# A change to a kernel

A Trainium2 kernel in raw Bass. Each change is traced through the code before it is run; then its result is given, and at the end why.

## The inputs

From the reference program:

~~~python
D_MODEL = 1024
BATCH = 1
SEQ = 512
DEPTH = 1
SSM_HEADS = 16
SSM_HEAD_DIM = 64
SSM_D_INNER = SSM_HEADS * SSM_HEAD_DIM
SSM_GROUPS = 2
SSM_STATE = 128
SSM_CONV_DIM = SSM_D_INNER + 2 * SSM_GROUPS * SSM_STATE
GDN_HEADS = 8
GDN_HEAD_K = 128
GDN_HEAD_V = 128
GDN_K_DIM = GDN_HEADS * GDN_HEAD_K
GDN_V_DIM = GDN_HEADS * GDN_HEAD_V
GDN_QKV_DIM = 2 * GDN_K_DIM + GDN_V_DIM
CONV_K = 4
CHUNK = 64
FFN_HIDDEN = -(-8 * D_MODEL // (3 * 256)) * 256
EPS = 1e-6
IN_SPLIT_SIZES = (SSM_D_INNER, SSM_CONV_DIM, SSM_HEADS,
                  GDN_QKV_DIM, GDN_V_DIM, GDN_HEADS, GDN_HEADS,
                  D_MODEL, D_MODEL)
IN_DIM = sum(IN_SPLIT_SIZES)
IN_SPLIT_IDX = tuple(int(i) for i in np.cumsum(IN_SPLIT_SIZES)[:-1])
_first_inputs = first_inputs
_narrow_inputs = first_inputs
HEAD_DIM = 64
RWKV_HEADS = 8
D_RWKV = RWKV_HEADS * HEAD_DIM
DECAY_LORA = 64
ICLR_LORA = 64
DECAY_SCALE = 0.606531
GN_EPS = 64e-5
ATT_HEADS = 8
D_ATT = ATT_HEADS * HEAD_DIM
def setup_inputs(seed=0):
    out = dict(first_inputs(seed))
    for name, value in second_inputs(seed + 1).items():
        if name != "x":
            out[name + "_2"] = value
    for name, value in third_inputs(seed + 2).items():
        if name != "x":
            out[name + "_3"] = value
    return out
def setup_inputs(seed=0):
    import zlib
    import numpy as np
    out = dict(_drawn_inputs(seed))
    spreads = {}
    factors = {'ssm_d': 3.338,
     'norm_w_2': 2.877,
     'w0_2': 3.382,
     'w_up_2': 3.684,
     'a0_2': 3.372,
     'a_up_2': 7.892,
     'k_k_2': 7.904,
     'r_k_2': 3.453,
     'gn_w_2': 6.388,
     'gn_b_2': 6.539,
     'q_gain_2': 8.0,
     'k_gain_2': 8.0,
     'w_b_out_2': 2.73,
     'ffn1_norm_3': 3.192,
     'mix_norm_3': 3.055,
     'a_ln_gain_3': 8.0,
     'a_ln_bias_3': 8.0,
     'a_b_s_3': 3.826,
     'b_q_norm_3': 6.55,
     'b_k_norm_3': 7.897,
     'b_lambda_q1_3': 64.0,
     'b_lambda_q2_3': 200.0,
     'b_lambda_k2_3': 8.0,
     'b_subln_3': 13.289,
     'ffn2_norm_3': 3.156}
    for name, (base, spread) in spreads.items():
        noise = np.random.default_rng([zlib.crc32(name.encode()), seed]).standard_normal(out[name].shape)
        drawn = base * np.exp(spread * noise) if base else spread * noise
        out[name] = __import__('jax').numpy.asarray(drawn.astype(out[name].dtype))
    for name, factor in factors.items():
        out[name] = (out[name] * factor).astype(out[name].dtype)
    return out
~~~

## The kernel

This version passes the check below. Parts that the changes do not touch are left out, as marked.

~~~python
import itertools
import math
from collections import namedtuple
import numpy as np
import concourse.bass as bass
from concourse import mybir
from contextlib import ExitStack
F32 = mybir.dt.float32
F32R = mybir.dt.float32r
I32 = mybir.dt.int32
ALU = mybir.AluOpType
ACT = mybir.ActivationFunctionType
AX = mybir.AxisListType
MUL, ADD, SUB, MAX, MIN = ALU.mult, ALU.add, ALU.subtract, ALU.max, ALU.min
# ... lines 15 to 18 left out
def constants():
# ... lines 20 to 44 left out
    inv = np.float32(500000.0) ** (-np.arange(0, 16, 2, dtype=np.float32) / np.float32(16))
    w = np.zeros((128, 1), np.float32)
    for b in (0, 8, 64, 72):
        w[b:b + 8, 0] = inv
    c["freq"] = w
    at, n = {}, 0
    for k, v in c.items():
        at[k] = (n, n + v.shape[1])
# ... lines 53 to 65 left out
WTS = {
# ... lines 67 to 69 left out
    "ada": (24, 8, 128), "pa": (17, 8, 128), "qkv2": (12, 8, 128), "gb": (4, 8, 128), "iq": (4, 8, 128),
# ... lines 71 to 79 left out
        self.sem, self.n, self.when, self.table = sem, 0, {}, None
    def begin(self):
        self.table, self.when, self.n = self.when if self.when else None, {}, 0
    def up(self, *event):
        self.n += 1
        if event:
            self.when[event] = self.n
        return self.sem, 1
    def now(self):
        return self.sem, self.n
    def at(self, *event):
        if self.table is None:
            return self.sem, 0
        return self.sem, self.table[event]
# ... lines 94 to 102 left out
    def wait_ge(self, sem, value):
        if value > self.had.get(id(sem), 0):
            self.had[id(sem)] = value
            if self.eng is not None:
                self.eng.wait_ge(sem, value)
class Dry:
    def it(self, *a, **kw):
        return self
    matmul = transpose = activation = tensor_tensor = tensor_scalar = scalar_tensor_tensor = it
    tensor_copy = reciprocal = tensor_tensor_scan = tensor_tensor_reduce = tensor_reduce = it
# ... lines 113 to 118 stand in the diff
    return ap.rearrange("p (a i) -> p a i", a=8)
NCN = constants()[0].shape[1]
CAT = constants()[1]
NW, NH, NT = 3, 4, 72
CH, AHEAD = 2, 2
SQ = (69, 70, 71)
# ... lines 125 to 152 left out
PART = dict(b_out=("a_out", (43, 44)), p_gdn=("p_ssm", YG[0:2]), b_proj=("a_proj", (66, 67)))
YD = tuple(range(34, 42))
GROUP = dict(b_out=4, b_out2=4, b_proj2=4)
# ... lines 156 to 161 left out
Inversion = namedtuple("Inversion", "U L d e p bx by bz levels")
Duo = namedtuple("Duo", "X Y Z nw w8 r k v lw a c kk m W sq mat tok inv z rs y g rr")
Attention = namedtuple("Attention", "X Y Z nw parts col name jv jq jk gains v q k e et o")
GS, RP, AS, INV = {}, {}, {}, {}
for h in range(8):
# ... lines 167 to 170 left out
    INV["g", h] = Inversion(U=s.kb, L=s.q, d=s.d, e=s.e, p=s.p, bx=s.X, by=s.Y, bz=s.Z, levels=3)
for p in range(4):
    b, xyz = (RS0, RS1)[p % 2], ((2, 3, 4), (5, 6, 7))[p % 2]
    RP[p] = Duo(*xyz, f"gw{p % 2}", r=b, k=b + 1, v=b + 2, lw=b + 3, a=b + 4, c=b + 5, kk=b + 6, m=b + 7, W=b + 8,
                 sq=b + 16, mat=((b + 9, b + 9, b + 3, b + 5), (b + 10, b + 10, b + 8, b + 16)),
                 tok=(b + 13, b + 14, b + 15), inv=(b + 11, b + 12), z=b + 4, rs=b + 1, y=b + 2, g=b + 3, rr=b + 5,
                 w8=f"w8{p % 2}")
    for hh in range(2):
        INV["r", p, hh] = Inversion(U=b + 9 + hh, L=b + (3, 13)[hh], d=b + (5, 14)[hh], e=b + (8, 15)[hh], p=b + 11 + hh, bx=xyz[0], by=xyz[1],
                               bz=xyz[2], levels=2)
# ... lines 181 to 189 left out
SMALL = dict(qk=1, nw=16, cs=8, mod=24, gc=8, hm=8, omu=17, al=24, iw=32, mx=8, lam=4, gm=24, gw0=32, gw1=32,
             nb0=4, nb1=4, w80=8, w81=8, aw0=64, aw1=64, ac0=4, ac1=4)
SMALL.update({k: PAT[k][1] - PAT[k][0] for k in HALVES})
NORM_OF = dict.fromkeys(("s_z", "s_xbc", "small", "g_qkv", "g_z", "gate_s", "gate_g"), 0)
NORM_OF.update(ff_in=1, f1g=4, f1u=4, in3=5, f2g=6, f2u=6)
NORM_OF.update(dict.fromkeys(("pa", "qkv2", "gb", "iq", "ik", "iw", "gm"), 3))
TAG = dict(p_ssm="yssm", p_gdn="ygdn", p_gdn2="ygdn2", w_out="m1", ff_dn="hid0", a_out="yr", b_out="yd", b_out2="yd2", w_o="m2", f1d="hid1", a_proj="yg",
# ... lines 197 to 220 left out
def IXN(qb, h):
    return 8 * (qb - 1) + h
def rm_bank(q, hh, i):
    return (q.X, q.Z)[hh] if i == 0 else ((q.X, q.Y), (q.Z, q.X), (q.Y, q.Z))[i - 1][hh]
SEG = {k: [[(x[0], float(x[1:])) for x in part.split("|")] for part in v.split()] for k, v in dict(
# ... lines 226 to 233 stand in the diff
    ry1="p.86 v.69", ry2a="s.61", ry2="p.89", ry2n="v2.4", ry3p="p.9", ry3="v2.9", rg="s.63", ixp="s.6", ixw="p.25 v.2",
    ixs="p.6 s.49 v.59", ixt="v1.4", ax="s.6", ap="s.6", av="p.44 s.6", an0="p.87", an1="s1.24", an2="v5.8", an2p="p.44",
    an3="s.6", sa="p.6 v1.46 s1.1", sb="v1.06", sc="p.27 s.44", sd="p.6", dg="s.6 v.69", do_="v.69", frq="p.44 v2.4", fr="p.44 v2.4",
    ft1="s.6 v.5", ft1s="s.63", ft1p="p.9", ft2="v4.1", ft2r="s.63", ft3="v1.44", fc1="p.9", fc2="v3.0", fc3="p.9", fc4="v.74", gv="s.6", gu="s.6", gvt="p.44 s1.13",
    gn="v1.33 s.81", gnn="v2.4", gn2="v1.4", gs="p.88 v1.38").items()}
HOP, SLACK, AHEAD_IN_CHAIN = 0.2, 0.3, 6
EVACUATE = ("conv", "sz", "hz", "gate", "branch", "part", "sh", "ax", "ap", "dg", "gv", "gu", "ixp", "ixw", "ixs", "gvt", "gs")
# ... lines 241 to 246 left out
AFTER = {
    "xd": lambda f: [("conv2", "xbc", f)] + [("cb", 0) if f == 0 else ("st", 0, 2) if f == 4 else ("xd", f - 1)],
    "bt": lambda g: [("conv2", "xbc", 8 + g), ("xd", 7) if g else ("sums", 3)],
    "cb": lambda g: [("conv2", "xbc", 10 + g), ("bt", g)] + ([("cm", 3, 1)] if g else []),
# ... lines 251 to 253 left out
    "che": lambda F, hh: [("ch", F, hh)], "cm": lambda F, hh: [("che", F, hh), ("cb", F // 4)],
    "sy": lambda F: [("cm", F, 0), ("cm", F, 1), ("sz", F), ("st", F // 4, 2)],
    "sn1": lambda g, f: [("sy", 4 * g + f)],
    "sn1p": lambda g, f: [("sn1", g, f), ("sn3", 3) if g else ("sums", 4)],
    "hq": lambda h: [("conv2", "qkv", 3 * h + 1)] + ([("ho2", h - 2)] if h >= 2 else [("hu", 0)] * h),
    "hn": lambda h: [("hqs", h)] + ([("branch", "p_ssm", 7, "gate_s", 7, M1[7], None)] if h >= 6 else []),
    "hnp": lambda h: [("hn", h)], "hg": lambda h: [("hq", h)], "hn2": lambda h: [("hnp", h)], "hb": lambda h: [("hn2", h)],
    "hu": lambda h: [("hb", h), ("hg", h)], "hk": lambda h: [("conv2", "qkv", 3 * h + 2), ("in_", 2, "g", h)],
    "hs1": lambda h, c: [("hs3", h, c - 1)], "hs2": lambda h, c: [("hs1", h, c) if c else ("hk", h)], "hs3": lambda h, c: [("hs2", h, c)],
    "ho": lambda h, c: [("hs3", h, c)], "hon": lambda h: [("ho", h, 3)], "hos": lambda h: [("hon", h)],
    "ho2": lambda h: [("hos", h), ("hz", h)] + ([("branch", "p_ssm", 7, "gate_s", 7, M1[7], None)] if h >= 4 else []),
    "i0": lambda *v: [("rm", v[1], 0) if v[0] == "r" else ("hu", v[1])],
    "il": lambda n, *v: ([("ix", n - 1) + v, ("ip", n - 1) + v] if n else [("i0",) + v]) + other("il", n, v),
    "ix": lambda n, *v: [("il", n) + v] + other("ix", n, v), "iu": lambda n, *v: [("in_", n) + v],
    "ip": lambda n, *v: [("il", n) + v] + ([("ip", n - 1) + v] if n else []) + other("ip", n, v),
    "it": lambda *v: [("ip", 2) + v], "iq": lambda n, *v: [("im", n - 1) + v if n else ("il", 2) + v],
    "im": lambda n, *v: [("iq", n) + v] * (n < 2) + [("in_", n - 1) + v if n else ("ip", 2) + v],
    "in_": lambda n, *v: [("im", n) + v, ("iu", n - 1) + v if n else ("it",) + v],
# ... lines 272 to 276 left out
    "s1": lambda p, c: [("s4", p, c - 1) if c else ("rz", p)], "s2": lambda p, c: [("s1", p, c)], "s4": lambda p, c: [("s2", p, c)],
    "s3": lambda p, c: [("s2", p, c)], "rg": lambda p: [("sh", 13 + p, RP[p].g)], "ry3p": lambda p: [("ry2n", p)],
    "ry3": lambda p: [("ry3p", p), ("rg", p)],
    "pair": lambda tag, k: {"yr": [("ry3", k), ("ixs", 3, 7)], "yd": [("do_", k)], "yd2": [("do_", k + 2)],
                              "ygdn": [("ho2", k), ("branch", "p_ssm", 7, "gate_s", 7, M1[7], None)]
# ... lines 282 to 284 left out
    "ixw": lambda: [("ixp", "iw", 0)], "ixs": lambda qb, h: [("ixp", "iq", 3), ("ixw",)],
# ... lines 286 to 289 left out
    "sa": lambda qb, *u: [("sc", m, qb - 1) + u for m in range(2 if u[0] == "d" else 1)] if qb else [("an3",) + u] + [("fr", u[1]), ("frq", u[1])] * (u[0] == "f"),
    "sb": lambda m, qb, *u: [("sa", qb) + u],
    "sc": lambda m, qb, *u: [("sb", m, qb) + u], "sd": lambda qb, *u: [("sc", m, qb) + u for m in range(2 if u[0] == "d" else 1)],
# ... lines 293 to 305 left out
def room(name, j):
    if name == "s_z":
        return [("sy", j - 1)] if j else []
    if name == "g_z":
        return [("hs3", j, 3)]
# ... lines 311 to 320 left out
    if name == "qkv2":
        return [("pair", "yr", j % 4 + 2)] if j % 4 < 2 else [("ry3", 2), ("ry3", 3), ("branch", "a_out", 7, "gm", 7, M2[7], None)]
# ... lines 323 to 339 left out
def merge(chains, *fills):
    out, end, n = [], {}, [0] * len(fills)
    left = [list(c) for c in chains]
    now = dict(p=0.0, v=0.0, s=0.0, g=0.0)
# ... lines 344 to 384 left out
        if pick is not None and (inside is None or pick[5][0] not in OPENERS):
# ... lines 386 to 390 left out
        when = now["p"]
# ... lines 392 to 404 left out
def inversion(v, levels):
    out = [("i0",) + v]
    for lev in range(3):
        out += [("il", lev) + v] + ([("ix", lev) + v] if lev < 2 else []) + [("ip", lev) + v]
    out += [("iq", 0) + v, ("it",) + v]
    for n in range(levels):
        out += [("im", n) + v] + ([("iu", n - 1) + v] if n else []) + ([("iq", n + 1) + v] if n + 1 < min(levels, 2) else []) + [("in_", n) + v]
    return out
def gdn_head(h):
    out = [("hq", h), ("hqs", h), ("hg", h), ("hn", h), ("hnp", h), ("hn2", h), ("hb", h), ("hu", h)]
    out += inversion(("g", h), 3) + [("hk", h)]
    for c in range(4):
        out += ([("hs1", h, c)] if c else []) + [("hs2", h, c), ("hs3", h, c), ("ho", h, c)]
    return out + [("hon", h), tiles("g_z", h, ("hz", h)), ("hos", h), ("ho2", h)]
def rwkv_pair(p):
# ... lines 420 to 422 left out
    out += [("rt", p, i) for i in range(3)] + [("rm", p, i) for i in (1, 2, 3)] + [("rz", p)]
# ... lines 424 to 429 left out
def dsa_job(f):
    u = ("d", f)
    out = attention(u)
    for qb in range(4):
        out += [("sa", qb) + u] + [(kind, m, qb) + u for kind in ("sb", "sc") for m in range(2)] + [("sd", qb) + u]
    return out + [("do_", f), ("pair", "yd", f) if f < 2 else ("pair", "yd2", f - 2)]
def diff_head(h):
    u = ("f", h)
    out = attention(u) + [("fr", h)]
    for qb in range(4):
        out += [("sa", qb) + u, ("sb", 0, qb) + u, ("sc", 0, qb) + u, ("sd", qb) + u]
# ... lines 441 to 444 left out
def residual(name, n):
    out = []
    norms = () if n is None else (2, 3) if n == 2 else (n,)
    for j in range(8):
# ... lines 449 to 451 left out
        for m in norms:
            out += [("sq", m, j)] + ([("acc", m, j)] if 1 <= j <= 6 else [])
# ... lines 454 to 474 left out
def gated(name, gname, g0, x, m=None, gates=True):
    out = []
    for j in range(8):
        if gates:
            out += tiles(gname, g0 + j, ("gate", gname, g0 + j, x[j]))
        out += tiles(name, j, ("branch", name, j, gname, g0 + j, x[j], m and m[j]))
    return out
def followed(name, gname, g0, x, m, tag):
    out = []
    for j in range(8):
        out += tiles(name, j, ("branch", name, j, gname, g0 + j, x[j], m[j])) + [("pair", tag, j - 2)] * (j > 1)
# ... lines 486 to 489 left out
def order():
# ... lines 491 to 524 left out
    ix = [("ixw",)] + [("ixs", qb, h) for qb in range(1, 4) for h in range(8)]
# ... lines 526 to 563 left out
def order_of_panels(steps):
    panel = [panel_of(s[1], s[2], CH * s[3]) for s in steps if first_of_panel(s)]
    out, loads, done, n = [], [], 0, 0
    for s in steps:
        if first_of_panel(s):
            while done < min(n + 1 + AHEAD, len(panel)):
                out.append(("split", done))
# ... lines 571 to 573 left out
        if s[0] == "splits":
            while done < s[1]:
                out.append(("split", done))
# ... lines 577 to 584 left out
    bank, before, had, pool, n = {}, {}, {}, (0, 1), 0
# ... lines 586 to 598 left out
def turns(steps):
    banks, had, out = dict(i0=("by",), il=("bx",), ix=("bz",), ip=("by",), it=("bx",), im=("bz",), in_=("bx",), iu=("by",)), {}, {}
    for s in steps:
        if s[0] in banks:
            v = s[1:] if s[0] in ("i0", "it") else s[2:]
# ... lines 604 to 616 left out
def build(nc, D, out):
    with ExitStack() as stack:
# ... lines 619 to 622 left out
        CN, PC, X = sbuf("CN", [128, NCN]), sbuf("PC", [128, NPC]), sbuf("X", [128, 8, 512])
# ... lines 624 to 630 left out
        bank = [stack.enter_context(nc.psum_tensor(f"bank{i}", [128, 512], F32))[:, :] for i in range(8)]
# ... lines 632 to 636 left out
        parts = dict(nw=sr[:, 0:8], gw0=sr[:, 8:24], gw1=sr[:, 24:40])
        def t(i):
            return tile[i]
# ... lines 640 to 655 left out
        s_l = {k: semaphore(f"s_load_{k}") for k in ("up", "gmlp", "diff")}
        STAGES = PN, NM, CV, SU, SS, IV, GD, BR, FF, RS, PR, AD, IX, RW, GM, DF, HF, AT = [
            Stage(semaphore, k) for k in ("panel", "norm", "conv", "sums", "ssm", "invert", "delta", "branch", "ffn", "residual",
                                          "pair", "ada", "index", "rwkv", "gmlp", "diff", "halves", "attention")]
        def free(name, j):
            of = {"s_xbc": CV.dve, "g_qkv": CV.dve, "small": SU.act, "s_z": SS.dve, "g_z": GD.dve, "gate_s": BR.act,
                  "gate_g": BR.act, "gm": BR.act, "pa": RW.dve, "ixw": IX.dve, "gb": AT.dve, "qkv2": AT.act, "gvt": GM.act,
                  "gsp": GM.dve, "ixs": IX.act, "iq": IX.act, "ik": IX.act, "iw": IX.act}
# ... lines 664 to 742 left out
        def tensor(e, w):
# ... lines 744 to 791 left out
            def transpose4(b, x):
                for m in range(4):
                    i = e.transpose(b[:, m * 128:m * 128 + 128], x[:, m * 128:m * 128 + 128], C("ident"))
                return i
            def quad(b, l, x):
                for m in range(4):
# ... lines 798 to 803 stand in the diff
                    w.wait_ge(*NM.dve.at("acc", n, 6))
                    token_sum(bank[NB[n]], t(SA[n][0]), 1, True, False).then_inc(*NM.pe.up("sum", n, 6))
                else:
                    w.wait_ge(*NM.act.at("sq", n, 7))
                    token_sum(bank[NB[n]], t(SA[n][2]), 1, False, True).then_inc(*NM.pe.up("sum", n, 7))
            def rmsp(n):
# ... lines 810 to 844 left out
            def cb(g):
                w.wait_ge(*CV.dve.at("out", "xbc", 10 + g))
                w.wait_ge(*SS.act.at("bt", g))
                quad(bank[5], t(XS[8 + g]), t(XS[10 + g])).then_inc(*SS.pe.up("cb", g))
# ... lines 849 to 861 left out
            def sy(F):
# ... lines 863 to 866 left out
                w.wait_ge(*SS.dve.at("cm", F, 0))
                w.wait_ge(*SS.dve.at("cm", F, 1))
                w.wait_ge(*SS.pool.at("cm", F, 1))
                for c in range(4):
                    s = slice(c * 128, c * 128 + 128)
                    for hh in range(2):
                        q = slice(64 * hh, 64 * hh + 64)
                        i = e.matmul(Y[q, s], v3(t(XD[F]))[:, c, q], t(S_CH[F % 2][hh][0])[:, s], start=True, stop=(c == 0))
                    for hh in range(2 if c else 0):
                        q = slice(64 * hh, 64 * hh + 64)
# ... lines 877 to 879 left out
            def sn1p(g, f):
                w.wait_ge(*SS.act.at("sq", g, f))
# ... lines 882 to 887 left out
            def corner(b, l, x, k):
                for m in range(4):
                    s = m * 128
                    i = e.matmul(b[0:64, s + 64:s + 128], l[k:k + 64, s:s + 64], x[k:k + 64, s + 64:s + 128], start=True, stop=True)
                return i
            def turn(*step):
                for (kind, *a), b in TURN.get(step, ()):
                    if kind in ("i0", "it"):
                        w.wait_ge(*IV.act.at("L" if kind == "i0" else "pt", tuple(a)))
                    else:
                        n, v = a[0], tuple(a[1:])
                        w.wait_ge(*(IV.act.at({"il": "e", "iu": "u"}[kind], v, n) if kind in ("il", "iu") else
                                    IV.dve.at({"ix": "d", "ip": "p", "im": "y", "in_": "m"}[kind], v, n)))
            def i0(*v):
                V_ = INV[v]
                for x in u_ready(v):
                    w.wait_ge(*x)
                turn("i0", *v)
                transpose4(bank[V_.by], t(V_.U)).then_inc(*IV.pe.up("L", v))
            def il(lev, *v):
                V_ = INV[v]
                w.wait_ge(*IV.dve.at("p0", v) if lev == 0 else IV.dve.at("d", v, lev - 1))
# ... lines 910 to 916 stand in the diff
                turn("ix", lev, *v)
                transpose4(bank[V_.bz], t(V_.e)).then_inc(*IV.pe.up("et", v, lev))
            def ip(lev, *v):
                V_ = INV[v]
# ... lines 921 to 927 stand in the diff
                turn("it", *v)
                transpose4(bank[V_.bx], t(V_.p)).then_inc(*IV.pe.up("pt", v))
            def im(n, *v):
                V_ = INV[v]
                if n < 2:
# ... lines 933 to 946 stand in the diff
                w.wait_ge(*IV.dve.at("m", v, n))
                turn("iu", n, *v)
                transpose4(bank[V_.by], t(V_.p)).then_inc(*IV.pe.up("u", v, n))
            def hq(h):
                q = GS[h]
# ... lines 952 to 969 left out
            def hu(h):
                q = GS[h]
                w.wait_ge(*GD.dve.at("kb", h))
                quad(bank[q.Z], t(q.k), t(q.kb)).then_inc(*GD.pe.up("bU", h))
                quad(bank[q.Y], t(q.k), t(q.q)).then_inc(*GD.pe.up("bQ", h))
            def hk(h):
# ... lines 976 to 979 left out
            def hs1(h, c):
                q = GS[h]
                s = slice(c * 128, c * 128 + 128)
                w.wait_ge(*GD.dve.at("S", h, c - 1))
                e.matmul(bank[(q.X, q.Y)[c % 2]][:, 0:128], t(q.k)[:, s], t(q.q)[:, 128 * (c % 2):128 * (c % 2) + 128],
                         start=True, stop=True).then_inc(*GD.pe.up("kS", h, c))
            def hs2(h, c):
# ... lines 987 to 992 stand in the diff
                q = GS[h]
                s = slice(c * 128, c * 128 + 128)
                vn = t(q.kb)[:, 128 + 128 * (c % 2):256 + 128 * (c % 2)]
                w.wait_ge(*GD.act.at("vn", h, c))
                if c < 3:
# ... lines 998 to 1022 left out
            def ixs(qb, h):
                W_ = 128 * (qb + 1)
                q = slice(64 * (h % 2), 64 * (h % 2) + 64)
                w.wait_ge(*IX.act.at("got", "iq", h // 2))
# ... lines 1027 to 1030 left out
            def ru(p):
# ... lines 1032 to 1036 left out
                for i in range(2):
                    g = slice(64 * i, 64 * i + 64)
                    j = e.matmul(bank[(q.X, q.Y)[i]], t(UPW)[g, p * 128:p * 128 + 128], t(WD)[g, :], start=True, stop=True)
                j.then_inc(*RW.pe.up("up", p))
            def r1p(p):
                q = RP[p]
                w.wait_ge(*RW.act.at("sqk", p))
                token_sum(bank[q.X], t(q.sq), 2, True, True).then_inc(*RW.pe.up("sum", p))
# ... lines 1045 to 1052 left out
            def rm(p, i):
# ... lines 1054 to 1067 left out
                for m in range(4):
                    s = slice(m * 128, m * 128 + 128)
                    for hh in range(2):
                        g = slice(64 * hh, 64 * hh + 64)
# ... lines 1072 to 1079 left out
            def s1(p, c):
                q = RP[p]
                tl, sc = c // 2, slice(c * 64, c * 64 + 64)
                g = slice(64 * (c % 2), 64 * (c % 2) + 64)
                Zc = t(q.z)[:, 128 * (c % 2):128 * (c % 2) + 128]
                b = bank[q.X]
                w.wait_ge(*(RW.dve.at("z", p, c - 1) if c else RW.pool.at("rs", p)))
# ... lines 1087 to 1090 left out
                e.matmul(b[g, 0:128], t(q.kk)[:, sc], Zc, start=True, stop=False)
                for hh in range(2):
                    cs = slice(64 * hh, 64 * hh + 64)
                    i = e.matmul(b[g, cs], t(q.mat[hh][2])[:, sc], v3(t(q.tok[0]))[:, tl, cs], start=False, stop=(hh == 1))
                i.then_inc(*RW.pe.up("s1", p, c))
            def s2(p, c):
                q = RP[p]
                sc = slice(c * 64, c * 64 + 64)
# ... lines 1099 to 1106 stand in the diff
                tl = c // 2
                g = slice(64 * (c % 2), 64 * (c % 2) + 64)
                w.wait_ge(*RW.dve.at("nu", p, c))
                e.matmul(bank[q.Y][:, 0:128], v3(t(q.tok[1]))[g, tl, :], v3(t(q.tok[0]))[g, tl, :], start=True, stop=False)
                e.matmul(bank[q.Y][:, 0:128], v3(t(q.tok[2]))[g, tl, :], t(q.rs)[g, 128:256], start=False,
                         stop=True).then_inc(*RW.pe.up("s4", p, c))
            def s3(p, c):
                q = RP[p]
                tl, sc = c // 2, slice(c * 64, c * 64 + 64)
# ... lines 1116 to 1118 left out
                e.matmul(Y[:, sc], Zc, t(q.r)[:, sc], start=True, stop=False)
                for hh in range(2):
                    hs = slice(64 * hh, 64 * hh + 64)
                    e.matmul(Y[hs, sc], v3(t(q.tok[0]))[:, tl, hs], t(q.mat[hh][3])[:, sc], start=False, stop=False)
                for hh in range(2):
                    hs = slice(64 * hh, 64 * hh + 64)
                    i = e.matmul(Y[hs, sc], t(q.rs)[:, 128 + 64 * hh:192 + 64 * hh], t(q.mat[hh][1])[:, sc], start=False,
# ... lines 1126 to 1131 left out
            def ry2(p):
                q = RP[p]
                w.wait_ge(*RW.act.at("sqy", p))
                token_sum(bank[q.Y], t(q.sq), 2, True, True).then_inc(*RW.pe.up("ysum", p))
# ... lines 1136 to 1158 left out
            def sa(qb, *u):
# ... lines 1160 to 1168 left out
                for m in range(2):
                    hs = slice(64 * m, 64 * m + 64)
# ... lines 1171 to 1173 left out
            def sc(m, qb, *u):
# ... lines 1175 to 1180 left out
            def sd(qb, *u):
                q = AS[u]
                heads = ((0, slice(0, 64)), (1, slice(64, 128))) if u[0] == "d" else ((0, slice(0, 128)),)
# ... lines 1184 to 1212 left out
            def ft1p(h):
                q = AS["f", h]
                w.wait_ge(*DF.act.at("sq", h))
                e.matmul(bank[q.Y], C("ones"), t(q.e[0]), start=True, stop=True).then_inc(*DF.pe.up("sum", h))
            def fc1(h):
                q = AS["f", h]
                w.wait_ge(*DF.act.at("sq", h))
# ... lines 1220 to 1224 left out
            do = dict(dense=dense, nsum=nsum, rmsp=rmsp, scaled=scaled, sums=sums, xd=xd, bt=bt, cb=cb, st=st, ch=ch, sy=sy,
                      sn1p=sn1p, sn2p=sn2p, i0=i0, il=il, ix=ix, ip=ip, it=it, im=im, in_=in_, iu=iu, hq=hq, hnp=hnp, hg=hg,
                      hb=hb, hu=hu, hk=hk, hs1=hs1, hs2=hs2, hs3=hs3, hos=hos, ada2=ada2, ixw=ixw, ixs=ixs, ru=ru, r1p=r1p,
                      r2p=r2p, r3p=r3p, rm=rm, rt=rt, s1=s1, s2=s2, s4=s4, s3=s3, ry1=ry1, ry2=ry2, ry3p=ry3p, av=av,
                      an0=an0, an2p=an2p, sa=sa, sc=sc, sd=sd, gvt=gvt, gs=gs, frq=frq, fr=fr, ft1p=ft1p, fc1=fc1, fc3=fc3)
            for kind, *a in ORDER:
                if kind in do:
                    do[kind](*a)
        def vector(e, w):
# ... lines 1234 to 1253 left out
            def newton_parts(g, x, xc, y, v, hi, lo, part=None, limit=None):
# ... lines 1255 to 1280 left out
                e.tensor_tensor(lo, y, hi.bitcast(F32), SUB).then_inc(*g.up())
            def acc(n, k):
                w.wait_ge(*NM.act.at("sq", n, k))
# ... lines 1284 to 1306 left out
            def h(n, k):
# ... lines 1308 to 1316 left out
                if k and (k % 2 or n == 3):
                    w.wait_ge(*NM.act.at("hi", n, k - 1))
                    if n == 3:
                        e.scalar_tensor_tensor(out=r(2 * k - 1), in0=t(SQ[(k - 1) % 3]), scalar=small["mod"][:, k - 1:k],
                                               in1=r(2 * k - 2).bitcast(F32), op0=ADD, op1=SUB).then_inc(*NM.dve.up("lo", n, k - 1))
                    else:
                        e.tensor_tensor(r(2 * k - 1), t(SQ[(k - 1) % 3]), r(2 * k - 2).bitcast(F32),
                                        SUB).then_inc(*NM.dve.up("lo", n, k - 1))
            def xg(n, k):
                w.wait_ge(*NM.act.at("hi", n, k))
                e.scalar_tensor_tensor(out=r(2 * k + 1), in0=X[:, k, :], scalar=gain(n, k), in1=r(2 * k).bitcast(F32), op0=MUL,
                                       op1=SUB).then_inc(*NM.dve.up("lo", n, k))
# ... lines 1329 to 1332 left out
            def pair(tag, k):
                src, hi, lo = PAIR[tag]
                w.wait_ge(*PR.act.at("hi", tag, k))
                e.tensor_tensor(r(lo[k]), t(src[k]), r(hi[k]).bitcast(F32), SUB).then_inc(*PR.dve.up("lo", tag, k))
# ... lines 1337 to 1382 left out
            def sums(n):
# ... lines 1384 to 1398 left out
                if n == 2:
# ... lines 1400 to 1402 left out
                    after(e.tensor_scalar(u, u, 1.0, None, SUB))
# ... lines 1404 to 1414 left out
                if n == 3:
# ... lines 1416 to 1419 left out
                    e.tensor_tensor(end[:, :, 0:24], v24(bank[6][:, 0:96]), tm[:, :, 0:24], SUB).then_inc(*SU.dve.up("end"))
                if n == 4:
# ... lines 1422 to 1424 left out
                    after(e.tensor_tensor(r(K_CUM)[64:128], bank[4][0:64], r(K_CUM)[0:64].bitcast(F32), SUB), "rows")
# ... lines 1426 to 1471 left out
            def cm(F, hh):
# ... lines 1473 to 1475 left out
                e.tensor_tensor(m_, m_, t(S_CB), MUL).then_inc(*SS.dve.up("cm", F, hh))
# ... lines 1477 to 1495 left out
            def sn3(F):
                x = t(XS[F])
                w.wait_ge(*SS.pe.at("r", F // 4))
                w.wait_ge(*SS.act.at("sq", F // 4, F % 4))
                e.scalar_tensor_tensor(out=x, in0=x, scalar=P("ssm_norm_w", F), in1=bank[4], op0=MUL,
                                       op1=MUL).then_inc(*SS.dve.up("yn", F))
            def i0(*v):
                V_ = INV[v]
                w.wait_ge(*IV.act.at("L", v))
                e.tensor_tensor(v3(t(V_.e)), v3(t(V_.L)), C("l16").unsqueeze(1).broadcast_to([128, 4, 128]),
                                MUL).then_inc(*IV.dve.up("e0", v))
                w.wait_ge(*IV.pool.at("d", v))
                e.tensor_tensor(v3(t(V_.p)), C("ident").unsqueeze(1).broadcast_to([128, 4, 128]), v3(t(V_.d)),
                                SUB).then_inc(*IV.dve.up("p0", v))
            def ix(lev, *v):
                V_ = INV[v]
                w.wait_ge(*IV.pe.at("et", v, lev))
                e.tensor_copy(t(V_.d), bank[V_.bz]).then_inc(*IV.dve.up("d", v, lev))
            def ip(lev, *v):
                V_ = INV[v]
                w.wait_ge(*IV.pe.at("p", v, lev))
                e.tensor_tensor(t(V_.p), t(V_.p), bank[V_.by], ADD).then_inc(*IV.dve.up("p", v, lev))
            def im(n, *v):
                V_ = INV[v]
# ... lines 1520 to 1532 stand in the diff
                q = GS[h]
                n = small[q.nw]
                w.wait_ge(*GD.act.at("sqk", h))
                e.tensor_reduce(n[:, 0:4], v3(t(q.e)), AX.X, ADD).then_inc(*GD.dve.up())
                w.wait_ge(*GD.act.at("sqq", h))
# ... lines 1538 to 1550 left out
            def hg(h):
                q = GS[h]
                w.wait_ge(*GD.pe.at("bG", h))
                e.tensor_tensor(v3(t(q.dec)), v3(bank[q.X]), kcols(K_TM)[:, :, 16 + h:17 + h].broadcast_to([128, 4, 128]),
                                SUB).then_inc(*GD.dve.up())
# ... lines 1556 to 1565 left out
            def hu(h):
# ... lines 1567 to 1569 left out
                e.tensor_tensor(t(q.kb), bank[q.Z], t(q.dec), MUL).then_inc(*GD.dve.up("U", h))
                w.wait_ge(*GD.pe.at("bQ", h))
                e.tensor_tensor(t(q.dec), t(q.dec), bank[q.Y], MUL).then_inc(*GD.dve.up("qk", h))
            def hk(h):
# ... lines 1574 to 1588 left out
            def hs1(h, c):
                q = GS[h]
                s = slice(c * 128, c * 128 + 128)
# ... lines 1592 to 1596 left out
            def hs3(h, c):
# ... lines 1598 to 1609 left out
                    e.tensor_copy(Sn, b).then_inc(*GD.dve.up("S", h, c))
            def hon(h):
# ... lines 1612 to 1651 left out
            def branch(name, j, gname, gj, x, m):
# ... lines 1653 to 1752 left out
            def r3(p):
# ... lines 1754 to 1756 left out
                e.tensor_scalar(m, a, 1.0, half("k_a", p), SUB, MUL).then_inc(*RW.dve.up())
# ... lines 1758 to 1768 left out
            def r4(p):
# ... lines 1770 to 1774 left out
                e.tensor_tensor(lw, c, lw, SUB).then_inc(*RW.dve.up("lw", p))
# ... lines 1776 to 1793 left out
            def s2(p, c):
# ... lines 1795 to 1799 left out
                e.tensor_scalar(t(q.rs)[g, 128:256], bank[q.X][g, 128:256], -1.0, None, MUL).then_inc(*RW.dve.up("nu", p, c))
# ... lines 1801 to 1962 left out
            def lam():
# ... lines 1964 to 1971 left out
                e.tensor_tensor(c[:, 2:3], c[:, 1:2], c[:, 0:1], SUB).then_inc(*DF.dve.up())
                w.wait_ge(*DF.dve.now())
                e.tensor_scalar(c[:, 2:3], c[:, 2:3], LAM_INIT, None, SUB).then_inc(*DF.dve.up("lam"))
# ... lines 1975 to 2028 left out
            do = dict(acc=acc, rms2=rms2, rms=rms, h=h, xg=xg, xscale=xscale, pair=pair, ffg=ffg, ffs=ffs, ffu=ffu, res=res,
                      conv=conv, conv2=conv2, sums=sums, xd=xd, st0=st0, st=st, ch=ch, cb=cb, cm=cm, sz=sz, sy=sy, sn2=sn2,
                      sn3=sn3, i0=i0, ix=ix, ip=ip, im=im, in_=in_, hn=hn, hg=hg, hb=hb, hu=hu, hk=hk, hs1=hs1, hs3=hs3,
                      hon=hon, ho2=ho2, hz=hz, part=part, branch=branch, ada0=ada0, ada=ada, ada3=ada3, halves=halves,
# ... lines 2033 to 2038 left out
        def scalar(e, w):
            def split(q):
# ... lines 2041 to 2047 left out
            def sq(n, k):
# ... lines 2049 to 2051 left out
                e.activation(t(SA[n][1 + k % 2 if k else 0]), X[:, k, :], ACT.Square,
                             scale=P("final_norm_w", k) if n == 3 else 1.0).then_inc(*NM.act.up("sq", n, k))
# ... lines 2054 to 2140 left out
            def sn1(g, f):
                w.wait_ge(*SS.dve.at("y", 4 * g + f))
                e.activation(t(YP[0][4 * g + f]), t(XS[4 * g + f]), ACT.Square).then_inc(*SS.act.up("sq", g, f))
            def i0(*v):
                V_ = INV[v]
                w.wait_ge(*IV.pe.at("L", v))
                e.activation(t(V_.L), bank[V_.by], ACT.Copy).then_inc(*IV.act.up("L", v))
            def il(lev, *v):
                V_ = INV[v]
                w.wait_ge(*IV.pe.at("sq", v, lev))
                e.activation(t(V_.e), bank[V_.bx], ACT.Copy).then_inc(*IV.act.up("e", v, lev))
            def it(*v):
                V_ = INV[v]
                w.wait_ge(*IV.pe.at("pt", v))
                e.activation(t(V_.U), bank[V_.bx], ACT.Copy).then_inc(*IV.act.up("pt", v))
            def iu(n, *v):
                V_ = INV[v]
                w.wait_ge(*IV.pe.at("u", v, n))
                e.activation(t(V_.U), bank[V_.by], ACT.Copy).then_inc(*IV.act.up("u", v, n))
# ... lines 2160 to 2174 left out
            def hs2(h, c):
# ... lines 2176 to 2179 left out
            def ho(h, c):
# ... lines 2181 to 2233 left out
            def r1(p):
                q = RP[p]
                w.wait_ge(*RW.dve.at("kk0", p))
                e.activation(t(q.sq), t(q.kk), ACT.Square).then_inc(*RW.act.up("sqk", p))
# ... lines 2238 to 2249 left out
            def s1(p, c):
                q = RP[p]
                g = slice(64 * (c % 2), 64 * (c % 2) + 64)
                w.wait_ge(*RW.pe.at("s1", p, c))
                w.wait_ge(*RW.pool.at("rs", p))
                e.activation(t(q.rs)[g, 0:128], bank[q.X][g, 0:128], ACT.Copy).then_inc(*RW.act.up("rs", p, c))
# ... lines 2256 to 2259 left out
            def ry2a(p):
                q = RP[p]
                w.wait_ge(*RW.dve.at("y1", p))
                e.activation(t(q.sq), t(q.y), ACT.Square).then_inc(*RW.act.up("sqy", p))
# ... lines 2264 to 2306 left out
            def sc(m, qb, *u):
# ... lines 2308 to 2358 left out
            def ft1s(h):
                q = AS["f", h]
                w.wait_ge(*DF.dve.at("oc", h))
                e.activation(t(q.e[0]), t(q.e[0]), ACT.Square, scale=2.0 ** -32).then_inc(*DF.act.up("sq", h))
# ... lines 2363 to 2366 left out
            do = dict(split=split, sq=sq, h=h, rb=rb, xg=xg, pair=pair, ffg=ffg, conv=conv, conv2=conv2, sums=sums, bt=bt,
                      che=che, sz=sz, sn1=sn1, i0=i0, il=il, it=it, iu=iu, hqs=hqs, hn2=hn2, hg=hg, hs2=hs2, ho=ho, hz=hz,
                      gate=gate, ada0=ada0, ixp=ixp, ixs=ixs, sh=sh, wd=wd, ru=ru, r1=r1, r4=r4, rt=rt, s1=s1, ry1a=ry1a,
                      ry2a=ry2a, rg=rg, ax=ax, av=av, ap=ap, an1=an1, an3=an3, sa=sa, sc=sc, dg=dg, gv=gv, gvt=gvt, gn=gn,
                      gu=gu, rope=rope, lam=lam, ft1=ft1, ft1s=ft1s, ft2r=ft2r)
            for kind, *a in ORDER:
                if kind in do:
                    do[kind](*a)
        def gpsimd(e, w):
            def split(q):
# ... lines 2377 to 2380 left out
                e.tensor_tensor(R[q % NH][:, 1024:1024 + n], W[p % NW][:, 0:n], R[q % NH][:, 0:n].bitcast(F32),
                                SUB).then_inc(*PN.pool.up("lo", key))
            def h(n, k):
                if n != 3 and k and k % 2 == 0:
                    w.wait_ge(*NM.act.at("hi", n, k - 1))
                    e.tensor_tensor(r(2 * k - 1), t(SQ[(k - 1) % 3]), r(2 * k - 2).bitcast(F32),
                                    SUB).then_inc(*NM.pool.up("lo", n, k - 1))
            def cm(F, hh):
# ... lines 2389 to 2391 left out
                e.tensor_tensor(c_, c_, t(XS[10 + F // 4]), MUL).then_inc(*SS.pool.up("cm", F, hh))
            def i0(*v):
                V_ = INV[v]
                w.wait_ge(s_c2, 16)
                for x in u_ready(v):
                    w.wait_ge(*x)
                e.tensor_tensor(v3(t(V_.d)), v3(t(V_.U)), C("u16").unsqueeze(1).broadcast_to([128, 4, 128]),
                                MUL).then_inc(*IV.pool.up("d", v))
            def iq(n, *v):
                V_ = INV[v]
                w.wait_ge(*(IV.pe.at("y", v, n - 1) if n else IV.pe.at("sq", v, 2)))
                e.tensor_tensor(v3(t(V_.d)), v3(t(V_.L)), C(f"q{16 << n}").unsqueeze(1).broadcast_to([128, 4, 128]),
                                MUL).then_inc(*IV.pool.up("q", v, n))
            def branch(name, j, gname, gj, x, m):
                if name in ("b_proj2", "b_out2"):
                    w.wait_ge(*BR.dve.at("part", name[:-1], j))
                    w.wait_ge(*BR.dve.at("got", name, j))
                    e.tensor_tensor(t(m), t(m), t(x), ADD).then_inc(*BR.pool.up("m", name, j))
            def mask0():
                w.wait_ge(*NM.dve.at("y", 3))
                e.memset(t(MASK[0])[:, 0:128], 0.0).then_inc(*IX.pool.up())
                w.wait_ge(*IX.pool.now())
                e.memset(t(MASK[0])[0:64, 64:128], NEG).then_inc(*IX.pool.up("mask"))
            def rz(p):
                q = RP[p]
                w.wait_ge(*RW.dve.at("mat", p, 1, 3))
                e.memset(t(q.z), 0.0).then_inc(*RW.pool.up("z", p))
                e.memset(t(q.rs), 0.0).then_inc(*RW.pool.up("rs", p))
            do = dict(split=split, h=h, cm=cm, i0=i0, iq=iq, branch=branch, mask0=mask0, rz=rz)
            for kind, *a in ORDER:
                if kind in do:
                    do[kind](*a)
        def sync(e, w):
            sent = [0]
            def fetch(upto):
                while sent[0] < min(upto, len(PANELS)):
                    p = sent[0]
                    name, j, k0, k1 = PANELS[p]
# ... lines 2430 to 2438 left out
            def split(q):
# ... lines 2440 to 2467 left out
            do = dict(split=split, ada=ada, begin=begin, store=store, load=load)
            for kind, *a in ORDER:
                if kind in do:
                    do[kind](*a)
# ... lines 2472 to 2501 left out
def layout(I):
# ... lines 2503 to 2519 left out
    A["iq"] = lay(w[:, 4224:4736])
# ... lines 2521 to 2538 left out
    up = np.zeros((128, 2, 512), np.float32)
# ... lines 2540 to 2546 left out
    two = np.tile
# ... lines 2548 to 2576 left out
~~~

## The check

Each version is built for the chip and then run in the instruction-level simulator with its race detector on. The run must end, and the outputs must be finite and agree with the reference within bounds. A version can fail by a data race, a semaphore race, a deadlock, NaN or inf, wrong values, a read of memory that it has not written, or a refusal by the build. The simulator fills memory that was never written with NaN and refuses most reads of bytes that still belong to an earlier tile. The race detector takes semaphore waits and drains, with what follows from them, as order. Queue order serves between TensorE's matmuls and transposes, except in the row-tile case below; on another engine it does not order a compute instruction's write after an earlier compute instruction's read, whatever the distance. It also counts as data races, when nothing orders them, two engines on one PSUM bank and 32-partition quadrant, reads included; two matmuls from different row tiles of one tiling mode into one bank and quadrant; and two Pool instructions in which different Q7 cores both read or both write the same 16 partitions, the cores being counted from each operand's start partition. A wait on an engine's compute instruction covers its earlier compute instructions. Most reads of SBUF or PSUM bytes last written under another tensor's name are refused, padding included.

## Change 1, to the kernel above

~~~diff
--- before.py
+++ after.py
@@ -113,6 +113,8 @@
     max = match_replace = memset = dma_start = then_inc = it
 def upper(ap):
     return ap[0:64, :].rearrange("p (t i) -> p t i", t=4)[:, :, 64:128]
+def lower(ap):
+    return ap[64:128, :].rearrange("p (t i) -> p t i", t=4)[:, :, 0:64]
 def v3(ap):
     return ap.rearrange("p (t i) -> p t i", t=4)
 def by_head(ap):
@@ -226,8 +228,8 @@
     dense="p1.36|s.25|g.58", sums="p.4 v1.0 s.4", xd="p.44 v.72", bt="p.44 s.6", cb="p.89 v.69", st0="v1.0", st="p.85 v1.3",
     ch="p.25 v.69", che="s1.75", cm="v.75|g1.2", sz="s.6 v.69", sy="p1.2 v1.6", sn1="s.62", sn1p="p.89", sn2="v2.7", sn2p="p.47", sn3="v.74",
     pair="s.63 v.77", hq="p.87", hqs="s1.23", hn="v6.2", hnp="p.44", hn2="s.6", hg="p.25 v1.4 s1.2", hb="p.25 v1.7",
-    hu="p1.78 v1.4", i0="p.44 s.6 v1.7", il="p.89 s.6", ix="p.44 v.69", iu="p.44 s.6", ip="p.89 v.69", it="p.44 s.6", iq="g1.3", im="p.89 v.69",
-    in_="p.89 v.69", hk="p.44 v2.4", hs1="p.24 v.35", hs2="p.24 s.28", hs3="p.5 v.33", ho="s.47", hon="v4.9",
+    hu="p1.78 v1.4", i0="p.44 s.6 v1.7", il="p.48 s.6", ix="p.44 v.69", iu="p.44 s.6", ip="p.48 v.69", it="p.44 s.6", iq="g1.3", im="p.48 v.69",
+    in_="p.48 v.69", hk="p.44 v2.4", hs1="p.24 v.35", hs2="p.24 s.28", hs3="p.5 v.33", ho="s.47", hon="v4.9",
     hos="p.44", ho2="v.85", hz="s.6 v.69", conv="s.6 v2.3", conv2="s.63 v.69", gate="s.6", branch="v1.05", part="v1.4", sh="s.6 v.74", wd="s.63",
     ru="p.53 s1.38", r1="v3.1 s.63", r1p="p.89", r2="v2.4", r2p="p.9", r3="v2.0", r3p="p.86", r3b="v1.3", r4="v4.3|s1.9",
     rm="p.95 v1.4", rt="p.44 s.6", rz="g.6", s1="p.45 s.27", s2="p.33 v.29", s4="p.45 v1.05", s3="p.55", ry1a="s.6",
@@ -798,6 +800,12 @@
                     s = slice(m * 128, m * 128 + 128)
                     i = e.matmul(b[:, s], l[:, s], x[:, s], start=True, stop=True)
                 return i
+            def blocks64(b, l, x):
+                for m in range(4):
+                    for k in (0, 64):
+                        g, s = slice(k, k + 64), slice(m * 128 + k, m * 128 + k + 64)
+                        i = e.matmul(b[g, s], l[g, s], x[g, s], start=True, stop=True)
+                return i
             def nsum(n, k):
                 w.wait_ge(s_c, 16)
                 if k == 6:
@@ -910,7 +918,7 @@
                 if lev:
                     w.wait_ge(*IV.act.at("e", v, lev - 1))
                 turn("il", lev, *v)
-                quad(bank[V_.bx], t(V_.d), t(V_.e)).then_inc(*IV.pe.up("sq", v, lev))
+                blocks64(bank[V_.bx], t(V_.d), t(V_.e)).then_inc(*IV.pe.up("sq", v, lev))
             def ix(lev, *v):
                 V_ = INV[v]
                 w.wait_ge(*IV.act.at("e", v, lev))
@@ -921,7 +929,7 @@
                 w.wait_ge(*IV.act.at("e", v, lev))
                 w.wait_ge(*(IV.dve.at("p", v, lev - 1) if lev else IV.dve.at("p0", v)))
                 turn("ip", lev, *v)
-                quad(bank[V_.by], t(V_.e), t(V_.p)).then_inc(*IV.pe.up("p", v, lev))
+                blocks64(bank[V_.by], t(V_.e), t(V_.p)).then_inc(*IV.pe.up("p", v, lev))
             def it(*v):
                 V_ = INV[v]
                 w.wait_ge(*IV.dve.at("p", v, 2))
@@ -933,14 +941,14 @@
                     w.wait_ge(*IV.pool.at("q", v, n))
                 w.wait_ge(*(IV.dve.at("m", v, n - 1) if n else IV.dve.at("p", v, 2)))
                 turn("im", n, *v)
-                i = corner(bank[V_.bz], t(V_.L), t(V_.p), 64) if n == 2 else quad(bank[V_.bz], t(V_.d), t(V_.p))
+                i = corner(bank[V_.bz], t(V_.L), t(V_.p), 64) if n == 2 else blocks64(bank[V_.bz], t(V_.d), t(V_.p))
                 i.then_inc(*IV.pe.up("y", v, n))
             def in_(n, *v):
                 V_ = INV[v]
                 w.wait_ge(*IV.dve.at("y", v, n))
                 w.wait_ge(*(IV.act.at("u", v, n - 1) if n else IV.act.at("pt", v)))
                 turn("in_", n, *v)
-                i = corner(bank[V_.bx], t(V_.U), t(V_.e), 0) if n == 2 else quad(bank[V_.bx], t(V_.U), t(V_.e))
+                i = corner(bank[V_.bx], t(V_.U), t(V_.e), 0) if n == 2 else blocks64(bank[V_.bx], t(V_.U), t(V_.e))
                 i.then_inc(*IV.pe.up("m", v, n))
             def iu(n, *v):
                 V_ = INV[v]
@@ -987,6 +995,7 @@
                 q = GS[h]
                 s = slice(c * 128, c * 128 + 128)
                 w.wait_ge(*(GD.dve.at("rv", h, c) if c else GD.dve.at("vb", h)))
+                w.wait_ge(*IV.dve.at("zero", ("g", h)))
                 e.matmul(bank[(q.X, q.Y)[c % 2]][:, 128:256], t(q.p)[:, s], t(q.kb)[:, 0:128] if c else t(q.e)[:, s],
                          start=True, stop=True).then_inc(*GD.pe.up("vn", h, c))
             def hs3(h, c):
@@ -1099,8 +1108,8 @@
                 g = slice(64 * (c % 2), 64 * (c % 2) + 64)
                 w.wait_ge(*RW.act.at("rs", p, c))
                 for hh in range(2):
-                    i = e.matmul(bank[q.X][g, 128 + 64 * hh:192 + 64 * hh], t(q.inv[hh])[:, sc],
-                                 t(q.rs)[:, 64 * hh:64 * hh + 64], start=True, stop=True)
+                    i = e.matmul(bank[q.X][g, 128 + 64 * hh:192 + 64 * hh], t(q.inv[hh])[g, sc],
+                                 t(q.rs)[g, 64 * hh:64 * hh + 64], start=True, stop=True)
                 i.then_inc(*RW.pe.up("s2", p, c))
             def s4(p, c):
                 q = RP[p]
@@ -1520,13 +1529,15 @@
                 w.wait_ge(*IV.pe.at("y", v, n))
                 if n == 2:
                     e.tensor_copy(upper(t(V_.e)), upper(bank[V_.bz])).then_inc(*IV.dve.up("y", v, n))
+                    w.wait_ge(*IV.pe.at("u", v, 1))
+                    e.memset(lower(t(V_.p)), 0.0).then_inc(*IV.dve.up("zero", v))
                     return
                 e.tensor_copy(t(V_.e), bank[V_.bz]).then_inc(*IV.dve.up("y", v, n))
             def in_(n, *v):
                 V_ = INV[v]
                 w.wait_ge(*IV.pe.at("m", v, n))
                 if n == 2:
-                    e.tensor_tensor(upper(t(V_.p)), upper(t(V_.p)), upper(bank[V_.bx]), SUB).then_inc(*IV.dve.up("m", v, n))
+                    e.tensor_scalar(upper(t(V_.p)), upper(bank[V_.bx]), -1.0, None, MUL).then_inc(*IV.dve.up("m", v, n))
                     return
                 e.tensor_tensor(t(V_.p), t(V_.p), bank[V_.bx], SUB).then_inc(*IV.dve.up("m", v, n))
             def hn(h):
~~~

### Trace

**Step 1. The hunks, in order.**
- H1: new view `lower`: partitions 64:128, columns 0:64 of each 128-block.
- H2: `SEG` costs of `il`, `ip`, `im`, `in_` fall from p.89 to p.48; these feed the order that `merge` builds.
- H3: new `blocks64`: eight 64×64 matmuls, diagonal blocks only.
- H4–H6: `il` (bank bx), `ip` (by), `im` (bz) and `in_` (bx), for n<2, use `blocks64` instead of `quad`.
- H7: tensor `hs2` waits on the new event `IV.dve "zero"`.
- H8: tensor `s2` contracts over partitions `g` only, of `inv[hh]` and `rs`.
- H9: vector `im` at n==2 waits on `IV.pe "u",1`, then zeroes `lower(p)`; `in_` at n==2 overwrites `upper(p)` with −bank.

**Step 2. Operands of `blocks64`.** For m=0, k=0: partitions 0:64, columns 0:64. For k=64: partitions 64:128, columns 64:128. For m=3, k=64: columns 448:512, in range. Both inputs and the output start at the same partition, 0 or 64. The Trainium skill, "TensorE: Matmul & The Clock Gate", takes the row tile from the inputs' start and the column tile from the output's start, at multiples of 32. The tiles are (0,0) and (64,64), which are legal.

**Step 3. Do the row tiles collide in one bank?** Row tile 0 writes quadrants 0–1 and row tile 64 writes quadrants 2–3 of the same bank. The check counts a race only for the same bank and quadrant, so the eight matmuls are clear of each other. Each has `start=True, stop=True`, so cleared written-bits harm no sum. Across steps, k=0 always lands on partitions 0:64. `corner` in `im` (k=64) writes `b[0:64]` of bz from row tile 64, while `im` n=1 wrote bz[0:64] from row tile 0. Between them stand `IV.dve "y",1` and `IV.dve "m",1`, which `im` n=2 waits on and which follows from `IV.pe "m",1`. That pair is ordered.

**Step 4. Who reads the off-diagonal blocks?** `blocks64` leaves [0:64, 64:128] and [64:128, 0:64] of every block unwritten. The evacuations still take the whole bank:
- scalar `il`: `e.activation(t(V_.e), bank[V_.bx], ACT.Copy)`
- vector `ip`: `tensor_tensor(t(V_.p), t(V_.p), bank[V_.by], ADD)`
- vector `im`: `tensor_copy(t(V_.e), bank[V_.bz])`
- vector `in_`: `tensor_tensor(t(V_.p), t(V_.p), bank[V_.bx], SUB)`

Were those bytes written before? Bank by: `i0` runs `transpose4(bank[V_.by], …)` over all 512 columns first. Bank bz: `ix` lev 0 runs `transpose4` before any `im`. Bank bx: for a GDN head, `hg` reads `v3(bank[q.X])` whole in the passing code, before the inversion. For an RWKV pair, `r1p` calls `token_sum(bank[q.X], …)`, whose body is left out, and `rm_bank` names X for `rm`. The names are `bank{i}` throughout. The stale bytes are therefore earlier matmul results, not never-written memory.

**Step 5. Does the stale data reach diagonal blocks?** Off-diagonals of e, p, d and U become garbage. `transpose4` moves off-diagonal blocks to off-diagonal blocks. `blocks64` reads only `l[g, s]`, `x[g, s]` on the diagonal. The masks `u16`, `l16`, `q16`, `q32` are defined in lines left out; by name and by `q{16 << n}` they sit inside 64-blocks, and 16→32→64 doubling stays there. The old `quad` results at these levels were then zero off the diagonal, and the diagonals are unchanged.

**Step 6. Growth of the garbage.** Off-diagonal p gains bank by three times and loses bank bx twice, additively. Garbage is never multiplied. A loop exists through `it` (p into bx) and `in_` n=0 (p − bx): it adds a few finite terms per inversion. No overflow follows from that.

**Step 7. Level n==2, GDN only (levels=3).** `corner(bz, L, p, 64)` reads `l[64:128, s:s+64]` of L, which only scalar `i0` writes, from a full transpose, and `x[64:128, s+64:s+128]` of p, a diagonal block. `corner(bx, U, e, 0)` reads `U[0:64, s:s+64]`, diagonal, and `e[0:64, s+64:s+128]`, freshly written by `upper(e)`. The old code formed upper(p) − bank with upper(p) zero; the new code writes −bank, which is equal and discards the garbage. One PSUM input, fp32, on VectorE is legal.

**Step 8. The memset of `lower(p)` and its neighbours.** It starts at partition 64 with 64 partitions and a 3-D view.
- Earlier reader on TensorE: `iu` n=1 transposes all of p. The wait `IV.pe.at("u", v, 1)` covers it.
- Order: for levels=3 the list runs im0, iq1, in_0, im1, iu0, in_1, im2, iu1, in_2. So vector `im` 2 waits on a TensorE step one place later. `iu` 1 needs `IV.dve "m",1`, issued before vector `im` 2, and its `turn` waits. Those concern the previous user of bank by; the body of `turns` is partly left out. That user precedes `iu` 1 in the order, but its vector evacuation could stand between `im` 2 and `iu` 1 on the vector queue, which would close a cycle.
- For a GDN head the bank set is `s.X, s.Y, s.Z`; `hq` waits for `ho2` h−2, so two heads alternate, apparently on separate sets, with the defining lines left out. Within the head, the previous user of by is `iu` 0, evacuated by ScalarE earlier. No cycle shows in the printed lines.
- Earlier VectorE read and write of p (`in_` 1): `IV.pe "y",2` follows `IV.dve "m",1`, so it is ordered.
- `corner` in `im` 2 reads partitions 64:128, columns 64:128, disjoint from `lower`, and is complete at "y",2.
- `in_` 2 writes `upper(p)`, disjoint bytes, after `IV.pe "m",2`, which covers earlier TensorE reads.

**Step 9. `hs2` and the counter.** `hs2` reads `t(q.p)[:, s]` whole: diagonals good, upper from `in_` 2, lower zero. The key `("zero", ("g", h))` matches `up("zero", v)` with v=("g", h). The extra increment shifts later counts, and `at` reads them from the dry-run table. One engine increments this semaphore. Upper(p) reaches `hs2` through the existing `hk`/"vb" path, left out and unchanged.

**Step 10. RWKV `s2` (levels=2, garbage stays in p).** `inv=(b+11, b+12)` is p. For c=0: g=0:64, columns 0:64. For c=1: g=64:128, columns 64:128. For c=7: g=64:128, columns 448:512. All are diagonal blocks. `rs[g, 0:128]` is written by scalar `s1` and waited on. The dropped half met zeros before. Output partitions equal input partitions, so each row tile keeps its quadrants of X. Other banks: `s4` writes Y, ordered by "nu". No other printed line reads `inv`; left-out lines are not judged.

**Step 11. The `SEG` costs.** They reorder steps. `turns` and event tables are recomputed from the order. Hazards that the old interleaving closed by chance cannot be seen in the printed lines.

**Step 12. Forecast.** No fault is certain. Possible ones, in rank: a race or stall from the new order, the forward wait of step 8, then stale PSUM bytes. The riskiest new access is the memset of `lower(t(V_.p))`, closed by `w.wait_ge(*IV.pe.at("u", v, 1))` before it and the "zero" wait in `hs2` after it. A pass is expected.

Verdict before the run: it passes the check (chance of passing: 70 in 100).

### Result

The version passed the check. It also gave the right result on a Trainium2 chip.

## Why change 1 passed

A near version failed with a data race:

~~~text
RaceCondition: Serialization hazard (Pool instruction with Q7 core 4 writing SBUF partitions 64-79 then Pool instruction with Q7 core 0 writing SBUF partitions 64-79): the earlier instruction is Pool instruction #66 and engine Pool is only synchronized with Pool instructions through #65 when the current instruction issues; two Q7 cores both reading, or both writing, the same 16 SBUF partitions at the same time can corrupt data and hang the Pool engine (seen on trn2 hardware). Make the Pool engine wait for the earlier instruction's completion before it issues the current one.
Earlier instruction:
[cut]
~~~

From that version to this one:

~~~diff
--- before.py
+++ after.py
@@ -996,5 +996,5 @@
                 s = slice(c * 128, c * 128 + 128)
                 w.wait_ge(*(GD.dve.at("rv", h, c) if c else GD.dve.at("vb", h)))
-                w.wait_ge(*IV.pool.at("zero", ("g", h)))
+                w.wait_ge(*IV.dve.at("zero", ("g", h)))
                 e.matmul(bank[(q.X, q.Y)[c % 2]][:, 128:256], t(q.p)[:, s], t(q.kb)[:, 0:128] if c else t(q.e)[:, s],
                          start=True, stop=True).then_inc(*GD.pe.up("vn", h, c))
@@ -1530,4 +1530,6 @@
                 if n == 2:
                     e.tensor_copy(upper(t(V_.e)), upper(bank[V_.bz])).then_inc(*IV.dve.up("y", v, n))
+                    w.wait_ge(*IV.pe.at("u", v, 1))
+                    e.memset(lower(t(V_.p)), 0.0).then_inc(*IV.dve.up("zero", v))
                     return
                 e.tensor_copy(t(V_.e), bank[V_.bz]).then_inc(*IV.dve.up("y", v, n))
@@ -2412,9 +2414,4 @@
                 e.tensor_tensor(v3(t(V_.d)), v3(t(V_.L)), C(f"q{16 << n}").unsqueeze(1).broadcast_to([128, 4, 128]),
                                 MUL).then_inc(*IV.pool.up("q", v, n))
-            def im(n, *v):
-                V_ = INV[v]
-                if n == 2:
-                    w.wait_ge(*IV.pe.at("u", v, 1))
-                    e.memset(lower(t(V_.p)), 0.0).then_inc(*IV.pool.up("zero", v))
             def branch(name, j, gname, gj, x, m):
                 if name in ("b_proj2", "b_out2"):
@@ -2432,5 +2429,5 @@
                 e.memset(t(q.z), 0.0).then_inc(*RW.pool.up("z", p))
                 e.memset(t(q.rs), 0.0).then_inc(*RW.pool.up("rs", p))
-            do = dict(split=split, h=h, cm=cm, i0=i0, iq=iq, im=im, branch=branch, mask0=mask0, rz=rz)
+            do = dict(split=split, h=h, cm=cm, i0=i0, iq=iq, branch=branch, mask0=mask0, rz=rz)
             for kind, *a in ORDER:
                 if kind in do:
~~~

The weakest place is `e.memset(lower(t(V_.p)), 0.0)`, which starts at partition 64. It holds because it is issued on VectorE.

The near version issued the same line on Pool. The rule comes from the message and the check: two Pool instructions may not have different Q7 cores write the same 16 partitions without a wait, with cores counted from the operand's start partition. From start 64, core 0 writes partitions 64-79. A full-width write uses core 4 there.

The message names only #66. The later instruction is the memset: it is the only Pool instruction that the repair takes away, and it starts at partition 64, which puts core 0 on partitions 64-79. The earlier one is likely an unrelated full-width write such as `split`, because `IV.pe.at("u", v, 1)` already follows this inversion's `iq` 1.

The remaining Pool memsets, in `mask0` and `rz`, start at partition 0, so their cores coincide.

The near version on a chip: not run.

On VectorE, the wait on `"u", v, 1` orders the memset after `iu` reads p. The `"zero"` wait in `hs2` orders the read after it. `blocks64` keeps its two row tiles in different quadrants.

The trace in hindsight. Steps 3, 7 and 8 decided the forecast. Step 8 closed the memset by its waits but did not note that the engine mattered, which the near version shows.

The pass settles three doubts for this build: the reordering from `SEG` (step 11), the forward wait on `iu` 1 (step 8) and the stale off-diagonal PSUM bytes (step 4).

Several steps rested on left-out lines: step 4 (bank bx for RWKV), step 5 (masks guessed from their names), step 8 (`turns`, bank sets) and step 9 (the "vb" path). Of the tiles that the inversion shares with the RWKV pair, step 10 checked only `inv`. It did not check that `mat` reuses the tiles U and, of hh=0, e, which carry garbage until `rm` likely rewrites them.

To carry over. When a change adds a Pool instruction whose operand starts at a partition other than 0, check that a wait or an explicit drain on Pool stands between it and Pool's other instructions on those partitions, earlier and later, or that the instruction sits on another engine. When matmuls shrink to diagonal blocks, list every reader of the parts left unwritten and what overwrites or zeroes them.
